# A small GpSimd add on a new scratch column, placed ahead of each accumulating DMA that builds the low half of a weight tile

A Trainium2 kernel in raw Bass, reviewed for correctness before it was run.

## The reference

~~~python
import jax, jax.numpy as jnp
from jax import lax
import numpy as np
D_MODEL = 1024
BATCH = 1
SEQ = 512
DEPTH = 1
DEC_BATCH = 1
DEC_SEQ = 32
PAST_LEN = 256
CHUNK = 64
N_META = 16
D_CONV = D_MODEL
CONV_K = 31
N_HEADS = 16
HEAD_DIM = D_MODEL // N_HEADS
D_ATTN = N_HEADS * HEAD_DIM
D_FF = 4 * D_MODEL
Q_BLOCK = 128
EPS = 1e-6
ATTN_SCALE = HEAD_DIM ** -0.5
OFF_Q = 2 * D_CONV
OFF_K = OFF_Q + D_ATTN
OFF_V = OFF_K + D_ATTN
OFF_G = OFF_V + D_ATTN
D_IN = OFF_G + 2 * D_MODEL
kernel_name = "stickbreak_conformer_hybrid_step"
def _rmsnorm(x, g):
    xf = x.astype(jnp.float32)
    y = xf * lax.rsqrt(jnp.mean(xf * xf, axis=-1, keepdims=True) + EPS)
    return (y * g.astype(jnp.float32)).astype(x.dtype)
def _layernorm(x, g, b):
    xf = x.astype(jnp.float32)
    xc = xf - jnp.mean(xf, axis=-1, keepdims=True)
    var = jnp.mean(xc * xc, axis=-1, keepdims=True)
    y = xc * lax.rsqrt(var + EPS) * g.astype(jnp.float32) + b.astype(jnp.float32)
    return y.astype(x.dtype)
def _in_proj(h, w_in):
    p = h @ w_in
    lead = p.shape[:-1]
    glu = p[..., :D_CONV] * jax.nn.sigmoid(p[..., D_CONV:OFF_Q])
    q = p[..., OFF_Q:OFF_K].reshape(*lead, N_HEADS, HEAD_DIM)
    k = p[..., OFF_K:OFF_V].reshape(*lead, N_HEADS, HEAD_DIM)
    v = p[..., OFF_V:OFF_G].reshape(*lead, N_HEADS, HEAD_DIM)
    return glu, q, k, v, p[..., OFF_G:]
def _conv_branch(ctx, w_dw, b_dw, g_ln, b_ln, w_pw2):
    y = lax.conv_general_dilated(ctx, w_dw[:, None, :].astype(ctx.dtype), window_strides=(1,), padding='VALID',
                                 dimension_numbers=('NWC', 'WIO', 'NWC'), feature_group_count=D_CONV)
    y = y + b_dw
    return jax.nn.silu(_layernorm(y, g_ln, b_ln)) @ w_pw2
def _stick_breaking(q, k, v, q_pos, k_pos):
    z = jnp.einsum('bqhd,bkhd->bhqk', q.astype(jnp.float32), k.astype(jnp.float32)) * ATTN_SCALE
    mask = k_pos[None, :] < q_pos[:, None]
    log_1m = jnp.where(mask, jax.nn.log_sigmoid(-z), 0.0)
    tail = lax.cumsum(log_1m, axis=3, reverse=True) - log_1m
    a = jnp.where(mask, jnp.exp(jax.nn.log_sigmoid(z) + tail), 0.0)
    return jnp.einsum('bhqk,bkhd->bqhd', a, v.astype(jnp.float32)).astype(v.dtype)
def _sb_prompt(q, k, v):
    B, T = q.shape[:2]
    n_blk = -(-T // Q_BLOCK)
    pad = n_blk * Q_BLOCK - T
    q_blocks = jnp.pad(q, ((0, 0), (0, pad), (0, 0), (0, 0)))
    q_blocks = q_blocks.reshape(B, n_blk, Q_BLOCK, N_HEADS, HEAD_DIM).transpose(1, 0, 2, 3, 4)
    k_pos = jnp.arange(T, dtype=jnp.int32)
    starts = jnp.arange(n_blk, dtype=jnp.int32) * Q_BLOCK
    def one_block(args):
        qb, s0 = args
        return _stick_breaking(qb, k, v, s0 + jnp.arange(Q_BLOCK, dtype=jnp.int32), k_pos)
    out = lax.map(one_block, (q_blocks, starts))
    out = out.transpose(1, 0, 2, 3, 4).reshape(B, n_blk * Q_BLOCK, N_HEADS, HEAD_DIM)
    return out[:, :T]
def _merge(conv_out, attn_out, gates, w_out):
    g_conv = jax.nn.sigmoid(gates[..., :D_MODEL])
    g_attn = jax.nn.sigmoid(gates[..., D_MODEL:])
    mixed = g_conv * conv_out + g_attn * attn_out.reshape(*attn_out.shape[:-2], D_ATTN)
    return mixed @ w_out
def _mlp(x, g, w_up, w_down):
    h = _rmsnorm(x, g)
    return jnp.square(jax.nn.relu(h @ w_up)) @ w_down
def _prompt_layer(x, g_mix, w_in, w_dw, b_dw, g_ln, b_ln, w_pw2, w_out, g_mlp, w_up, w_down):
    glu, q, k, v, gates = _in_proj(_rmsnorm(x, g_mix), w_in)
    ctx = jnp.pad(glu, ((0, 0), (CONV_K - 1, 0), (0, 0)))
    conv_out = _conv_branch(ctx, w_dw, b_dw, g_ln, b_ln, w_pw2)
    attn_out = _sb_prompt(q, k, v)
    x = x + _merge(conv_out, attn_out, gates, w_out)
    x = x + _mlp(x, g_mlp, w_up, w_down)
    return x, k, v, glu[:, -(CONV_K - 1):]
def _sample_layer(x, meta_x, cache_k, cache_v, cache_conv,
                  g_mix, w_in, w_dw, b_dw, g_ln, b_ln, w_pw2, w_out, g_mlp, w_up, w_down):
    B, S, _ = x.shape
    P = cache_k.shape[1]
    glu, q, k, v, gates = _in_proj(_rmsnorm(x, g_mix), w_in)
    ctx = jnp.concatenate([cache_conv.astype(glu.dtype), glu], axis=1)
    conv_out = _conv_branch(ctx, w_dw, b_dw, g_ln, b_ln, w_pw2)
    kv_meta = _rmsnorm(meta_x, g_mix) @ w_in[:, OFF_K:OFF_G]
    k_meta = jnp.broadcast_to(kv_meta[:, :D_ATTN].reshape(1, N_META, N_HEADS, HEAD_DIM), (B, N_META, N_HEADS, HEAD_DIM))
    v_meta = jnp.broadcast_to(kv_meta[:, D_ATTN:].reshape(1, N_META, N_HEADS, HEAD_DIM), (B, N_META, N_HEADS, HEAD_DIM))
    k_all = jnp.concatenate([k_meta.astype(k.dtype), cache_k.astype(k.dtype), k], axis=1)
    v_all = jnp.concatenate([v_meta.astype(v.dtype), cache_v.astype(v.dtype), v], axis=1)
    L = N_META + P + S
    q_pos = N_META + P + jnp.arange(S, dtype=jnp.int32)
    attn_out = _stick_breaking(q, k_all, v_all, q_pos, jnp.arange(L, dtype=jnp.int32))
    x = x + _merge(conv_out, attn_out, gates, w_out)
    x = x + _mlp(x, g_mlp, w_up, w_down)
    return x, k, v, ctx[:, -(CONV_K - 1):]
def setup_inputs(seed: int = 0) -> dict:
    key = jax.random.key(seed)
    ks = jax.random.split(key, 20)
    nrm = jax.random.normal
    f32 = jnp.float32
    return {
        "x_prompt": nrm(ks[0], (BATCH, SEQ, D_MODEL), f32),
        "x_sample": nrm(ks[1], (DEC_BATCH, DEC_SEQ, D_MODEL), f32),
        "cache_k": nrm(ks[2], (DEPTH, DEC_BATCH, PAST_LEN, N_HEADS, HEAD_DIM), f32),
        "cache_v": nrm(ks[3], (DEPTH, DEC_BATCH, PAST_LEN, N_HEADS, HEAD_DIM), f32),
        "cache_conv": 0.5 * nrm(ks[4], (DEPTH, DEC_BATCH, CONV_K - 1, D_CONV), f32),
        "meta": nrm(ks[5], (N_META, D_MODEL), f32),
        "g_mix": 1.0 + 0.1 * nrm(ks[6], (DEPTH, D_MODEL), f32),
        "w_in": nrm(ks[7], (DEPTH, D_MODEL, D_IN), f32) * D_MODEL ** -0.5,
        "w_dw": nrm(ks[8], (DEPTH, CONV_K, D_CONV), f32) * CONV_K ** -0.5,
        "b_dw": 0.02 * nrm(ks[9], (DEPTH, D_CONV), f32),
        "g_ln_conv": 1.0 + 0.1 * nrm(ks[10], (DEPTH, D_CONV), f32),
        "b_ln_conv": 0.02 * nrm(ks[11], (DEPTH, D_CONV), f32),
        "w_pw2": nrm(ks[12], (DEPTH, D_CONV, D_MODEL), f32) * D_CONV ** -0.5,
        "w_out": nrm(ks[13], (DEPTH, D_MODEL, D_MODEL), f32) * D_MODEL ** -0.5,
        "g_mlp": 1.0 + 0.1 * nrm(ks[14], (DEPTH, D_MODEL), f32),
        "w_up": nrm(ks[15], (DEPTH, D_MODEL, D_FF), f32) * D_MODEL ** -0.5,
        "w_down": nrm(ks[16], (DEPTH, D_FF, D_MODEL), f32) * D_FF ** -0.5,
        "g_final": 1.0 + 0.1 * nrm(ks[17], (D_MODEL,), f32),
    }
def reference(x_prompt, x_sample, cache_k, cache_v, cache_conv, meta, g_mix, w_in, w_dw, b_dw,
              g_ln_conv, b_ln_conv, w_pw2, w_out, g_mlp, w_up, w_down, g_final):
    assert x_sample.shape[1] <= CHUNK
    B = x_prompt.shape[0]
    meta_p = jnp.broadcast_to(meta.astype(x_prompt.dtype)[None], (B, N_META, D_MODEL))
    xp = jnp.concatenate([meta_p, x_prompt], axis=1)
    xs = x_sample
    meta_x = meta.astype(x_sample.dtype)
    kp, vp, cp, ks_, vs_, cs_ = [], [], [], [], [], []
    for l in range(DEPTH):
        layer_w = (g_mix[l], w_in[l], w_dw[l], b_dw[l], g_ln_conv[l], b_ln_conv[l],
                   w_pw2[l], w_out[l], g_mlp[l], w_up[l], w_down[l])
        xp, k_l, v_l, c_l = _prompt_layer(xp, *layer_w)
        kp.append(k_l); vp.append(v_l); cp.append(c_l)
        xs, k_l, v_l, c_l = _sample_layer(xs, meta_x, cache_k[l], cache_v[l], cache_conv[l], *layer_w)
        ks_.append(k_l); vs_.append(v_l); cs_.append(c_l)
        if l + 1 < DEPTH:
            meta_x = _prompt_layer(meta_x[None], *layer_w)[0][0]
    y_prompt = _rmsnorm(xp, g_final)[:, N_META:]
    y_sample = _rmsnorm(xs, g_final)
    new_k_prompt = jnp.stack(kp)
    new_v_prompt = jnp.stack(vp)
    new_conv_prompt = jnp.stack(cp)
    new_k_sample = jnp.stack(ks_)
    new_v_sample = jnp.stack(vs_)
    new_conv_sample = jnp.stack(cs_)
    return (y_prompt, y_sample, new_k_prompt, new_v_prompt, new_conv_prompt, new_k_sample, new_v_sample, new_conv_sample)
_drawn_inputs = setup_inputs
def setup_inputs(seed=0):
    import zlib
    import numpy as np
    out = dict(_drawn_inputs(seed))
    spreads = {}
    factors = {'b_dw': 4.637, 'b_ln_conv': 8.0}
    for name, (base, spread) in spreads.items():
        noise = np.random.default_rng([zlib.crc32(name.encode()), seed]).standard_normal(out[name].shape)
        drawn = base * np.exp(spread * noise) if base else spread * noise
        out[name] = __import__('jax').numpy.asarray(drawn.astype(out[name].dtype))
    for name, factor in factors.items():
        out[name] = (out[name] * factor).astype(out[name].dtype)
    return out
~~~

## The kernel before

This version passed the check below.

Parts that the change does not touch are left out, as marked.

~~~python
from contextlib import ExitStack
import concourse.bass as bass
from concourse import mybir
P = 128
ACT = mybir.ActivationFunctionType
ALU = mybir.AluOpType
F32 = mybir.dt.float32
F32R = mybir.dt.float32r
BF16 = mybir.dt.bfloat16
D = 1024
KC = D // P
HEADS, HD = 16, 64
META, SEQ, DEC = 16, 512, 32
PAST = 256
TAPS = 31
PAD = TAPS - 1
FF = 4 * D
EPS = 1e-6
TOK = META + SEQ + DEC
OUTTOK = SEQ + DEC
HALF, HALFO = TOK // 2, OUTTOK // 2
KEYS = 5 * P
NEG = -1e30
LOOP_UNITS = 6
N_LOOP = KC * LOOP_UNITS
RING_LOOP, RING = 3, 4
GROUPS_PER_STAGE = KC // 4
ROUNDS = 4
N_GROUPS = (3 + 2 * ROUNDS) * GROUPS_PER_STAGE
T_Q, T_K, T_KC, T_V, T_VT, T_A, T_B, T_G = range(8)
LOOP_TILES = 8
X_TILES = 5
X_EMPTIED = (3, 2)
FIRST_POST = X_TILES + KC * LOOP_TILES + 1
WARM_UP = 16
KT = [(0, 0, 512, 0), (1, 0, 400, 112), (2, 0, 272, 240), (2, 304, 144, 368)]
LAST, N_LAST = (1, 400), META + DEC
S_CACHE0, S_CACHE1, S_OWN = (2, 272), (2, 448), (1, 416)
BANKS = (0, 2, 1)
BANK_COLS = (512, 448, 480)
S_PV = 448
def build(nc, x_prompt, x_sample, cache_k, cache_v, cache_conv, meta, g_mix, w_in, w_dw, b_dw,
          g_ln_conv, b_ln_conv, w_pw2, w_out, g_mlp, w_up, w_down, g_final,
          y_prompt, y_sample, new_k_prompt, new_v_prompt, new_conv_prompt,
          new_k_sample, new_v_sample, new_conv_sample):
    xp, xs = x_prompt[0], x_sample[0]
    def weight(w, name):
        return w.rearrange("(k p) (n c) -> p k n c", p=P, c=P)
    win_v = weight(w_in[0], "in")
    wpw_v = weight(w_pw2[0], "pw2")
    wout_v = weight(w_out[0], "out")
    wup_v = weight(w_up[0], "up")
    wdown_v = w_down[0].rearrange("(r k p) (n c) -> p r k n c", p=P, k=KC, c=P)
    ck_v = cache_k[0, 0].rearrange("(t p) h d -> p t (h d)", p=P).rearrange("p t (n c) -> p t n c", c=P)
    cv_v = cache_v[0, 0].rearrange("(t p) h d -> p t (h d)", p=P).rearrange("p t (n c) -> p t n c", c=P)
    def rows(o):
        return o[0, 0].rearrange("t h d -> t (h d)").rearrange("t (n c) -> t n c", c=P)
    nkp, nvp, nks, nvs = rows(new_k_prompt), rows(new_v_prompt), rows(new_k_sample), rows(new_v_sample)
    ncp = new_conv_prompt[0, 0].rearrange("t (n c) -> t n c", c=P)
    ncs = new_conv_sample[0, 0].rearrange("t (n c) -> t n c", c=P)
    with ExitStack() as ctx:
        def sb(name, shape, dt=F32, where=ctx):
            return where.enter_context(nc.sbuf_tensor(name, shape, dt))
        def sem(name):
            return ctx.enter_context(nc.semaphore(name))
        w_raw = sb("w_raw", [P, RING, KC, P])
        w_hi = sb("w_hi", [P, RING, KC, P], F32R)
        w_lo = sb("w_lo", [P, RING, KC, P], F32R)
        xT = sb("xT", [P, KC, TOK])
        r_hi = sb("r_hi", [P, KC, TOK], F32R)
        r_lo = sb("r_lo", [P, KC, TOK], F32R)
        ident = sb("ident", [P, P])
        ident_b = sb("ident_b", [P, P], BF16)
        ones = sb("ones", [P, P])
        tri = sb("tri", [P, P], F32R)
        negones = sb("negones", [P, P], F32R)
        own_all = sb("own_all", [P, P], F32R)
        own_own = sb("own_own", [P, P], F32R)
        cache_meta = sb("cache_meta", [P, P], F32R)
        neg_diag = sb("neg_diag", [P, P], BF16)
        neg_last = sb("neg_last", [P, N_LAST], BF16)
        cw = sb("cw", [P, KC, PAD + TAPS])
        vecs = sb("vecs", [P, 6 * KC])
        eps_col = sb("eps_col", [P, 1])
        rstd_tok = sb("rstd_tok", [P, 5])
        rstd = sb("rstd", [P, TOK])
        keys = ExitStack()
        k_hi = sb("k_hi", [P, TOK], F32R, where=keys)
        k_lo = sb("k_lo", [P, TOK], F32R, where=keys)
        keys.close()
        n32 = sb("n32", [P, 2, TOK])
        sq = n32[:].rearrange("p a c -> p (a c)")[:, 0:D]
        S1, S2, CC = slice(0, 400), slice(400, 672), slice(672, 704)
        SUMS = 704
        def ring_end(buf):
            return buf[:, RING_LOOP].rearrange("p k c -> p (k c)")[:, 0:SUMS]
        sums, sums_hi, sums_lo = ring_end(w_raw), ring_end(w_hi), ring_end(w_lo)
        def vec(n, k):
            return vecs[:, n * KC + k:n * KC + k + 1]
        G_MIX, B_DW, G_LN, B_LN, G_MLP, G_FINAL = range(6)
        late = ExitStack()
        u_hi = sb("u_hi", [P, KC, OUTTOK], F32R, where=late)
        u_lo = sb("u_lo", [P, KC, OUTTOK], F32R, where=late)
        late.close()
        mid = ExitStack()
        yconv = sb("yconv", [P, KC, OUTTOK], where=mid)
        mixed = sb("mixed", [P, KC, OUTTOK], where=mid)
        sum_y = sb("sum_y", [P, OUTTOK], where=mid)
        loop = ExitStack()
        vT = sb("vT", [P, KEYS], where=loop)
        ck_tok = sb("ck_tok", [P, 2, P], where=loop)
        start = ExitStack()
        x_tok = sb("x_tok", [P, 5, D], where=start)
        cw_rows = sb("cw_rows", [PAD + TAPS, D], where=start)
        vec_rows = sb("vec_rows", [6 * KC, P], where=start)
        mat_f = sb("mat_f", [P, 5, P], where=start)
        diag = sb("diag", [P, 5, P], where=start)
        start.close()
        qT = sb("qT", [P, OUTTOK], where=loop)
        ckT = sb("ckT", [P, 2 * P], where=loop)
        a_sb = sb("a_sb", [P, TOK], where=loop)
        gate_b = sb("gate_b", [P, TOK], where=loop)
        sp = sb("sp", [P, 3, 512], where=loop)
        ez = sb("ez", [P, 3, 512], where=loop)
        sp_hi = sb("sp_hi", [P, 3, 512], F32R, where=loop)
        sp_lo = sb("sp_lo", [P, 3, 512], F32R, where=loop)
        heads2 = (sp, ez)
        kT = sb("kT", [P, KEYS], where=loop)
        v_tok = sb("v_tok", [P, 5, P], where=loop)
        k_tok = sb("k_tok", [P, 5, P], where=loop)
        glu_tok = sb("glu_tok", [92, P], where=loop)
        cv_tok = sb("cv_tok", [P, 2, P], where=loop)
        CTX_CACHE = PAD + META + SEQ
        CTX_S = CTX_CACHE + PAD
        CONV_COLS = CTX_S + DEC - META - PAD
        conv_in = sb("conv_in", [P, CTX_S + DEC], where=loop)
        acc = sb("acc", [P, 2, CONV_COLS], where=loop)
        cw_cur = sb("cw_cur", [P, PAD + TAPS], where=loop)
        bdw_cur = sb("bdw_cur", [P, 1], where=loop)
        gate_a = sb("gate_a", [P, OUTTOK], where=loop)
        q_hi = sb("q_hi", [P, OUTTOK], F32R, where=loop)
        q_lo = sb("q_lo", [P, OUTTOK], F32R, where=loop)
        loop.close()
        post = ExitStack()
        gate_c = sb("gate_c", [P, KC, OUTTOK], where=post)
        part = sb("part", [P, 2, OUTTOK], where=post)
        sum_sq = sb("sum_sq", [P, OUTTOK], where=post)
        rows_back = ExitStack()
        y_tok = sb("y_tok", [P, 5, D], where=rows_back)
        rows_back.close()
        s_hi = sb("s_hi", [P, KC, OUTTOK], F32R, where=post)
        s_lo = sb("s_lo", [P, KC, OUTTOK], F32R, where=post)
        post.close()
        mid.close()
        dense = ctx.enter_context(nc.psum_tensor("dense", [P, 2, 2, 512], F32))
        z = ctx.enter_context(nc.psum_tensor("z", [P, 3, 512], F32))
        pv = ctx.enter_context(nc.psum_tensor("pv", [P, 512], F32))
        x_loaded = [sem(f"x_loaded{t}") for t in range(X_TILES)]
        rows_loaded = sem("rows_loaded")
        raw_loop = [sem(f"raw_loop{n}") for n in range(LOOP_UNITS)]
        raw_post = [sem(f"raw_post{n}") for n in range(4)]
        ck_loaded, cv_loaded = sem("ck_loaded"), sem("cv_loaded")
        hi_done = sem("hi_done")
        lo_done = [sem(f"lo_done{n}") for n in range(RING)]
        tile_done = sem("tile_done")
        emptied = [sem("emptied0"), sem("emptied1")]
        consts, mats = sem("consts"), sem("mats")
        rows_turned, rows_kept = sem("rows_turned"), sem("rows_kept")
        sq_done, root_done, diag_done, spread = (sem(n) for n in ("sq_done", "root_done", "diag_done", "spread"))
        sums_step, sums_done, sumshi_done = sem("sums_step"), sem("sums_done"), sem("sumshi_done")
        eps_set, mean_kept = sem("eps_set"), sem("mean_kept")
        ln_step, rstd_done = sem("ln_step"), sem("rstd_done")
        n32_done, nhi_done, r_ready = sem("n32_done"), sem("nhi_done"), sem("r_ready")
        cur_done = sem("cur_done")
        r_ready_pool, qhi_done, khi_done = sem("r_ready_pool"), sem("qhi_done"), sem("khi_done")
        a_kept, gb_abs, gb_exp, gb_ln, gb_log, gb_done = (sem(n) for n in ("a_kept", "gb_abs", "gb_exp", "gb_ln", "gb_log", "gb_done"))
        ga_abs, ga_exp, ga_ln, ga_log, ga_done = (sem(n) for n in ("ga_abs", "ga_exp", "ga_ln", "ga_log", "ga_done"))
        glu_done, tap_done, y_done = sem("glu_done"), sem("tap_done"), sem("y_done")
        q_kept, ckT_kept, k_kept, v_kept = sem("q_kept"), sem("ckT_kept"), sem("k_kept"), sem("v_kept")
        vtok_kept, ktok_kept, glutok_kept = sem("vtok_kept"), sem("ktok_kept"), sem("glutok_kept")
        z_scored, abs_done, exp_done, log_done = sem("z_scored"), sem("abs_done"), sem("exp_done"), sem("log_done")
        sp_done, sphi_done, splo_done = sem("sp_done"), sem("sphi_done"), sem("splo_done")
        cum_done, prob_done, pv_done = sem("cum_done"), sem("prob_done"), sem("pv_done")
        mix_s_done, mix_done, gates_done = sem("mix_s_done"), sem("mix_done"), sem("gates_done")
        kv_out = sem("kv_out")
        sumy_done, mean_done, centred, ysq_done, ssum_done = (sem(n) for n in ("sumy_done", "mean_done", "centred", "ysq_done", "ssum_done"))
        var_done, u_done, silu_done, s_ready = (sem(n) for n in ("var_done", "u_done", "silu_done", "s_ready"))
        m_done, mhi_done, m_ready = (sem(n) for n in ("m_done", "mhi_done", "m_ready"))
        x2sq_done, x2sum_done, ss2_done = (sem(n) for n in ("x2sq_done", "x2sum_done", "ss2_done"))
        h2_ready, u32_done, uhi_done, u_ready = (sem(n) for n in ("h2_ready", "u32_done", "uhi_done", "u_ready"))
        fin_done = sem("fin_done")
        xg_done, turned, half_kept = sem("xg_done"), sem("turned"), sem("half_kept")
        y_by_dve, y_by_act, y_out = sem("y_by_dve"), sem("y_by_act"), sem("y_out")
        zeroed = sem("zeroed")
        POOL_LOWS = (3, 6)
        def lows_before(k):
            by_pool = sum(c < k for c in POOL_LOWS)
            return k - by_pool, by_pool
        def tile(i, t):
            return X_TILES + LOOP_TILES * i + t
        LOOP_USES = N_LOOP // RING_LOOP
        def lows_of_loop(i, u):
            return 16 * ((LOOP_UNITS // RING_LOOP) * i + u // RING_LOOP + 1)
        def lows_of_post(g, n):
            return 16 * ((LOOP_USES if n < RING_LOOP else 0) + g + 1)
        UNIT_TILE = (T_Q, T_K, T_V, T_A, T_B, T_G)
        def emptied_at(g, n):
            return X_EMPTIED[n % 2] + 2 * g + n // 2 + 1
        def psum2(slot, half):
            return dense[:, slot, :, 0:half]
        def cols2(ap, half):
            return ap.rearrange("p (h c) -> p h c", c=half)
        block = ctx.enter_context(nc.Block())
        @block.sync
        def _(sync):
            for t, dst, src in ((0, x_tok[0:META, 0, :], meta), (0, x_tok[META:P, 0, :], xp[0:P - META]),
                                (1, x_tok[:, 1, :], xp[P - META:2 * P - META]), (2, x_tok[:, 2, :], xp[2 * P - META:3 * P - META]),
                                (3, x_tok[:, 3, :], xp[3 * P - META:4 * P - META]),
                                (4, x_tok[0:META, 4, :], xp[4 * P - META:SEQ]), (4, x_tok[META:META + DEC, 4, :], xs)):
                sync.dma_start(dst, src).then_inc(x_loaded[t], 16)
            for n, v in enumerate((g_mix, b_dw, g_ln_conv, b_ln_conv, g_mlp)):
                sync.dma_start(vec_rows[n * KC:(n + 1) * KC, :], v[0].rearrange("(k p) -> k p", p=P)).then_inc(rows_loaded, 16)
            sync.dma_start(vec_rows[5 * KC:, :], g_final.rearrange("(k p) -> k p", p=P)).then_inc(rows_loaded, 16)
            sync.dma_start(cw_rows[0:PAD, :], cache_conv[0, 0]).then_inc(rows_loaded, 16)
            sync.dma_start(cw_rows[PAD:, :], w_dw[0]).then_inc(rows_loaded, 16)
            BASE = [2 * KC, 3 * KC, 4 * KC, 0, KC, 6 * KC]
            def loads(i, first):
                for u in range(LOOP_UNITS):
                    if not (first and u < RING_LOOP):
                        sync.wait_ge(lo_done[u % RING_LOOP], lows_of_loop(i, u) - 16)
                    sync.dma_start(w_raw[:, u % RING_LOOP], win_v[:, :, bass.ds(BASE[u] + i, 1), :].rearrange("p k n c -> p k (n c)")).then_inc(raw_loop[u], 16)
                    if u == 0:
                        if not first:
                            sync.wait_ge(ckT_kept, i)
                        sync.dma_start(ck_tok[:], ck_v[:, :, bass.ds(i, 1), :].rearrange("p t n c -> p t (n c)")).then_inc(ck_loaded, 16)
                    if u == 5:
                        if not first:
                            sync.wait_ge(pv_done, i)
                        sync.dma_start(cv_tok[:], cv_v[:, :, bass.ds(i, 1), :].rearrange("p t n c -> p t (n c)")).then_inc(cv_loaded, 16)
            loads(0, True)
            with sync.Fori(1, KC) as i:
                loads(i, False)
            for n in range(4):
                if n < RING_LOOP:
                    sync.wait_ge(lo_done[n], 16 * LOOP_USES)
                if n == RING_LOOP:
                    sync.wait_ge(splo_done, 4 * HEADS)
                sync.dma_start(w_raw[:, n], win_v[:, :, 5 * KC + n, :]).then_inc(raw_loop[n] if n < RING_LOOP else raw_post[n], 16)
            def load_group(g, view):
                for n in range(4):
                    sync.wait_ge(lo_done[n], lows_of_post(g, n) - 16)
                    sync.dma_start(w_raw[:, n], view(n)).then_inc(raw_post[n], 16)
            load_group(1, lambda n: win_v[:, :, 5 * KC + 4 + n, :])
            for first_group, view in ((2, wpw_v), (4, wout_v)):
                with sync.Fori(0, 2) as j:
                    load_group(first_group + j, lambda n: view[:, :, bass.ds(4 * j + n, 1), :].rearrange("p k n c -> p k (n c)"))
            with sync.Fori(0, 2) as rr:
                with sync.Fori(0, 4) as j:
                    load_group(6 + 8 * rr + j, lambda n: wup_v[:, :, bass.ds(16 * rr + 4 * j + n, 1), :].rearrange("p k n c -> p k (n c)"))
                for half in range(2):
                    with sync.Fori(0, 2) as j:
                        load_group(10 + 2 * half + 8 * rr + j, lambda n: wdown_v[:, bass.ds(2 * rr + half, 1), :, bass.ds(4 * j + n, 1), :].rearrange("p r k n c -> p (r k) (n c)"))
            for t, done, count in ((0, y_by_dve, 2), (2, y_by_act, 2), (1, y_by_dve, 4), (3, y_by_act, 4)):
                sync.wait_ge(done, count)
                sync.dma_start(y_prompt[0, t * P:(t + 1) * P, :], y_tok[:, t, :]).then_inc(y_out, 16)
            sync.wait_ge(y_by_dve, 5)
            sync.wait_ge(y_by_act, 5)
            sync.dma_start(y_sample[0], y_tok[0:DEC, 4, :]).then_inc(y_out, 16)
            sync.wait_ge(y_out, 16 * 5)
        @block.gpsimd
        def _(pool):
            pool.memset(ident[:], 0.0).then_inc(consts, 1)
            pool.memset(ones[:], 1.0).then_inc(consts, 1)
            pool.memset(neg_diag[:], 0.0).then_inc(consts, 1)
            pool.memset(neg_last[:], 0.0).then_inc(consts, 1)
            pool.memset(mat_f[:], -1.0).then_inc(consts, 1)
            pool.memset(kT[:, TOK + META:KEYS], 0.0).then_inc(zeroed, 1)
            pool.memset(vT[:, TOK + META:KEYS], 0.0).then_inc(zeroed, 1)
            pool.memset(conv_in[:, 0:PAD], 0.0).then_inc(zeroed, 1)
            pool.memset(sum_y[:], 0.0).then_inc(zeroed, 1)
            done = 5
            def select(ap, pattern, base, mult, fill, op=ALU.is_ge):
                nonlocal done
                pool.wait_ge(consts, done)
                pool.affine_select(out=ap, in_=ap, pattern=pattern, compare_op=op, fill=fill, base=base, channel_multiplier=mult).then_inc(consts, 1)
                done += 1
            select(ident[:], [[-1, P]], 0, 1, 1.0, ALU.not_equal)
            select(neg_diag[:], [[1, P]], -1, -1, NEG)
            select(neg_last[:, 0:META], [[1, META]], -1, -1, NEG)
            neg_own = neg_last[:, META:]
            select(neg_own, [[1, DEC]], META - 1, -1, NEG)
            select(neg_own, [[0, DEC]], META + DEC - 1, -1, 0.0)
            select(neg_own, [[0, DEC]], META + DEC + META - 1, -1, NEG)
            select(neg_own, [[0, DEC]], -META, 1, NEG)
            M0 = META + DEC
            select(mat_f[:, 0, :], [[-1, P]], 0, 1, 0.0)
            select(mat_f[:, 2, :], [[0, P]], M0 - 1, -1, 0.0)
            select(mat_f[:, 3, 0:M0], [[-1, M0]], 0, 1, 0.0)
            select(mat_f[:, 3, 0:M0], [[0, M0]], M0 - 1, -1, 0.0)
            select(mat_f[:, 3, M0:P], [[0, P - M0]], M0 - 1, -1, 0.0)
            select(mat_f[:, 3, M0:P], [[1, P - M0]], M0 - 1, -1, -1.0)
            select(mat_f[:, 4, :], [[1, P]], -M0, 0, 0.0)
            pool.wait_ge(consts, done)
            pool.tensor_copy(ident_b[:], ident[:]).then_inc(mats, 1)
            for n, m in enumerate((tri, negones, own_all, own_own, cache_meta)):
                pool.tensor_copy(m[:], mat_f[:, n, :]).then_inc(mats, 1)
            def low(u, s):
                pool.wait_ge(hi_done, u + 1)
                pool.dma_start(w_lo[:, s].bitcast(F32), w_raw[:, s], accum_op=ALU.add).then_inc(lo_done[s], 16)
            low(0, 0)
            low(1, 1)
            for k in POOL_LOWS:
                pool.wait_ge(nhi_done, k + 1)
                pool.tensor_tensor(r_lo[:, k, :], n32[:, k % 2, :], r_hi[:, k, :].bitcast(F32), ALU.subtract).then_inc(r_ready_pool, 1)
            low(2, 2)
            with pool.Fori(1, N_LOOP // RING_LOOP) as j:
                for s in range(RING_LOOP):
                    low(RING_LOOP * j + s, s)
            with pool.Fori(0, N_GROUPS) as g:
                for s in range(RING):
                    low(N_LOOP + RING * g + s, s)
        @block.tensor
        def _(pe):
            def claim(slot, n):
                pe.wait_ge(emptied[slot], n)
            def passes(wslot, slot, m_hi, m_lo, c0, half, k):
                for n, (w, m) in enumerate(((w_hi, m_hi), (w_hi, m_lo), (w_lo, m_hi))):
                    for h in range(2):
                        mm = nc.tensor.matmul(dense[:, slot, h, 0:half], w[:, wslot, k, :], m[:, k, c0 + h * half:c0 + (h + 1) * half],
                                              start=(k == 0 and n == 0), stop=(k == KC - 1 and n == 2))
                return mm
            def dense_unit(wslot, slot, m_hi, m_lo, c0, half, chunk_ready=None):
                for k in range(KC):
                    if chunk_ready is not None:
                        pe.wait_ge(chunk_ready[0], chunk_ready[1] + k)
                    mm = passes(wslot, slot, m_hi, m_lo, c0, half, k)
                mm.then_inc(tile_done, 1)
            pe.wait_ge(consts, 2)
            for _ in range(WARM_UP):
                nc.tensor.matmul(z[:, 0, 0:P], ones[:], ones[:], start=True, stop=True)
            pe.wait_ge(consts, 6)
            for t in range(X_TILES):
                n = P if t < 4 else META + DEC
                pe.wait_ge(x_loaded[t], 32 if t in (0, 4) else 16)
                if t >= 2:
                    claim(t % 2, t // 2)
                for k in range(KC):
                    mm = nc.tensor.transpose(dense[:, t % 2, k // 4, (k % 4) * P:(k % 4) * P + n], x_tok[0:n, t, k * P:(k + 1) * P], ident[0:n, 0:n])
                mm.then_inc(tile_done, 1)
            pe.wait_ge(rows_loaded, 16 * 8)
            for k in range(KC):
                nc.tensor.transpose(z[:, 0, k * 61:(k + 1) * 61], cw_rows[:, k * P:(k + 1) * P], ident[0:61, 0:61])
            nc.tensor.transpose(z[:, 1, 0:6 * KC], vec_rows[:], ident[0:6 * KC, 0:6 * KC]).then_inc(rows_turned, 1)
            for t in range(X_TILES):
                n = P if t < 4 else META + DEC
                pe.wait_ge(diag_done, t + 1)
                dst = z[:, 2, t * P:(t + 1) * P] if t < 4 else pv[:, 0:n]
                mm = nc.tensor.matmul(dst, ones[0:n, :], diag[0:n, t, 0:n], start=(t in (0, 4)), stop=True, skip_group_check=True)
            mm.then_inc(spread, 1)
            pe.wait_ge(rows_kept, 2)
            for _ in range(WARM_UP):
                nc.tensor.matmul(z[:, 0, 0:P], ones[:], ones[:], start=True, stop=True)
            pe.wait_ge(mats, 6)
            def scores(i, hh, first=False):
                r = slice(hh * HD, (hh + 1) * HD)
                if hh == 0:
                    pe.wait_ge(ckT_kept, i + 1)
                    pe.wait_ge(q_kept, i + 1)
                    pe.wait_ge(k_kept, i + 1)
                def score(bank, off, keys, q0, q1, start=False):
                    return nc.tensor.matmul(z[:, bank, off:off + q1 - q0], keys, qT[r, q0:q1], start=start, stop=False, skip_group_check=True)
                def score_split(bank, off, j, q0, start=False):
                    for n, (kp, qp) in enumerate(((k_hi, q_hi), (k_hi, q_lo), (k_lo, q_hi))):
                        nc.tensor.matmul(z[:, bank, off:off + SEQ - q0], kp[r, j * P:(j + 1) * P], qp[r, q0:SEQ], start=(start and n == 0), stop=False, skip_group_check=True)
                def mask(bank, off, m):
                    return nc.tensor.matmul(z[:, bank, off:off + m.shape[1]], ident_b[:], m, start=False, stop=False, skip_group_check=True)
                score(*S_CACHE0, ckT[r, 0:P], SEQ, OUTTOK, start=True)
                score(*S_CACHE1, ckT[r, P:2 * P], SEQ, OUTTOK)
                score_split(0, 0, 0, 0, start=True)
                mask(0, 0, neg_diag[:, META:P]).then_inc(z_scored, 1)
                for j in (2, 3):
                    bank, off, _, q0 = KT[j]
                    score_split(bank, off, j, q0)
                    mm = mask(bank, off, neg_diag[:])
                mm.then_inc(z_scored, 1)
                if hh == 0 and not first:
                    pe.wait_ge(mix_s_done, i)
                bank, off, _, q0 = KT[1]
                score_split(bank, off, 1, q0, start=True)
                mask(bank, off, neg_diag[:])
                score(*LAST, kT[r, 4 * P:5 * P], SEQ - META, OUTTOK)
                mask(*LAST, neg_last[:]).then_inc(z_scored, 1)
            def cumulate(head):
                pe.wait_ge(splo_done, 4 * head + 4)
                def add(m, dst, n, parts, src):
                    for part_ in parts:
                        mm = nc.tensor.matmul(z[:, dst[0], dst[1]:dst[1] + n], m[:], part_[src], start=False, stop=False, skip_group_check=True)
                    return mm
                def own(m, dst, n, src):
                    return add(m, dst, n, (sp_hi, sp_lo), (slice(None), src[0], slice(src[1], src[1] + n)))
                def summed(m, dst, n, src):
                    return add(m, dst, n, (sums_hi, sums_lo), (slice(None), src))
                n1, n2, n3 = (KT[j][2] for j in (1, 2, 3))
                own(tri, (0, 0), SEQ, (0, 0))
                own(tri, (2, 0), BANK_COLS[2], (2, 0))
                own(tri, (1, 0), n1, (1, 0))
                own(own_own, LAST, N_LAST, LAST)
                own(negones, (2, n2 - n3), n3 + DEC, KT[3][0:2])
                for cache in (S_CACHE0, S_CACHE1):
                    own(own_all, (2, cache[1] - META), N_LAST, LAST)
                summed(negones, (0, SEQ - n1), n1, S1)
                summed(negones, (1, n1 - n2), n2, S2)
                summed(cache_meta, S_OWN, DEC, CC).then_inc(cum_done, 1)
            def values(i, first=False):
                both = [(slice(hh * HD, (hh + 1) * HD), heads2[hh]) for hh in range(2)]
                pe.wait_ge(vtok_kept, i + 1)
                pe.wait_ge(cv_loaded, 16 * (i + 1))
                if not first:
                    pe.wait_ge(mix_done, i)
                pe.wait_ge(prob_done, 3 * (2 * i + 1) + 3)
                for n, (bank, off, cols, q0) in enumerate(KT):
                    for r, prob in both:
                        nc.tensor.matmul(pv[r, q0:SEQ], v_tok[:, n, r], prob[:, bank, off:off + cols], start=(n == 0), stop=False, skip_group_check=True)
                for r, prob in both:
# ... lines 425 to 521 left out
            for h in range(2):
                mm = nc.tensor.matmul(z[:, h, 0:HALFO], ones[:], sum_y[:, h * HALFO:(h + 1) * HALFO], start=True, stop=True)
            mm.then_inc(mean_done, 1)
            for f in (4, 5):
                gate_conv(f)
            pe.wait_ge(ssum_done, KC)
            for h in range(2):
                mm = nc.tensor.matmul(z[:, h, 0:HALFO], ones[:], sum_sq[:, h * HALFO:(h + 1) * HALFO], start=True, stop=True)
            mm.then_inc(var_done, 1)
            for f in (6, 7):
# ... lines 532 to 539 left out
            for h in range(2):
                mm = nc.tensor.matmul(z[:, h, 0:HALFO], ones[:], n32[:, 1, h * HALFO:(h + 1) * HALFO], start=True, stop=True)
            mm.then_inc(ss2_done, 1)
            for n in range(1, 4):
# ... lines 544 to 575 left out
            for t in range(5):
                n = P if t < 4 else DEC
                mm = nc.tensor.matmul(dense[0:n, 1, 0, t:t + 1], n32[:, 1, t * P:t * P + n], ones[:, 0:1], start=(t == 0), stop=True, skip_group_check=True)
            mm.then_inc(ss2_done, 1)
        @block.scalar
        def _(act):
# ... lines 582 to 596 left out
            LAST_TOK = META + DEC
# ... lines 598 to 790 left out
            def up(g, f, n, half):
                U = 2 * KC * ((g0 - 6) // 8) + f
# ... lines 793 to 843 left out
        def _(dve):
# ... lines 845 to 876 left out
            def conv(i, taps):
                for k in taps:
# ... lines 879 to 881 left out
                    else:
                        dve.wait_ge(tap_done, TAPS * i + k - 1)
                        nc.vector.scalar_tensor_tensor(dst, src, w, dst, ALU.mult, ALU.add).then_inc(tap_done, 1)
            def gate_mix(i):
                mixed_cur = mixed[:, bass.ds(i, 1), :].rearrange("p n c -> p (n c)")
# ... lines 887 to 893 left out
            def conv_end(i):
                y_cur = yconv[:, bass.ds(i, 1), :].rearrange("p n c -> p (n c)")
                dve.wait_ge(tap_done, TAPS * (i + 1))
                nc.vector.scalar_tensor_tensor(y_cur[:, 0:SEQ], acc[:, 0, 0:SEQ], bdw_cur[:, 0:1], acc[:, 1, 0:SEQ], ALU.add, ALU.add)
                nc.vector.scalar_tensor_tensor(y_cur[:, SEQ:], acc[:, 0, CONV_COLS - DEC:], bdw_cur[:, 0:1], acc[:, 1, CONV_COLS - DEC:], ALU.add, ALU.add).then_inc(y_done, 1)
                dve.wait_ge(y_done, i + 1)
                nc.vector.tensor_tensor(sum_y[:], sum_y[:], y_cur, ALU.add).then_inc(sumy_done, 1)
            CONV = [range(a, b) for a, b in ((0, 8), (8, 11), (11, 12), (12, 13), (13, 16), (16, 24), (24, 27), (27, 28), (28, 29), (29, TAPS))]
            def turn(i, prev=None):
# ... lines 903 to 906 left out
                def softplus_sum(head, n, hh):
                    sp = heads2[hh]
                    b, c = BANKS[n], BANK_COLS[BANKS[n]]
                    dve.wait_ge(log_done, 3 * head + n + 1)
                    nc.vector.scalar_tensor_tensor(sp[:, b, 0:c], z[:, b, 0:c], 0.0, sp[:, b, 0:c], ALU.max, ALU.add).then_inc(sp_done, 1)
                def softplus_low(head, n, hh):
                    sp = heads2[hh]
# ... lines 914 to 918 left out
                def tile_sums(head, hh):
                    sp = heads2[hh]
                    dve.wait_ge(sp_done, 3 * head + 3)
                    nc.vector.tensor_copy(sums[:, S2.start:S2.start + n2 - n3], sp[:, 2, 0:n2 - n3])
                    nc.vector.tensor_tensor(sums[:, S2.stop - n3:S2.stop], sp[:, 2, n2 - n3:n2], sp[:, 2, o3:o3 + n3], ALU.add)
                    nc.vector.tensor_tensor(sums[:, CC], sp[:, 2, S_CACHE0[1]:S_CACHE0[1] + DEC], sp[:, 2, S_CACHE1[1]:S_CACHE1[1] + DEC], ALU.add)
                    nc.vector.tensor_copy(sums[:, 0:n1 - n2], sp[:, 1, 0:n1 - n2]).then_inc(sums_step, 1)
                    dve.wait_ge(sums_step, 2 * head + 1)
                    last = sums[:, S2.stop - META:S2.stop]
                    nc.vector.tensor_tensor(last, last, sp[:, 1, LAST[1]:LAST[1] + META], ALU.add).then_inc(sums_step, 1)
                    dve.wait_ge(sums_step, 2 * head + 2)
                    nc.vector.tensor_tensor(sums[:, n1 - n2:n1], sp[:, 1, n1 - n2:n1], sums[:, S2], ALU.add).then_inc(sums_done, 1)
                def sums_low(head):
                    dve.wait_ge(sumshi_done, head + 1)
# ... lines 933 to 994 left out
            for k in range(KC + 1):
                if k < KC:
                    nc.vector.tensor_tensor(yconv[:, k, :], yconv[:, k, :], rstd[:, 0:OUTTOK], ALU.subtract).then_inc(centred, 1)
                if k >= 1:
                    dve.wait_ge(ysq_done, k)
                    if k >= 2:
                        dve.wait_ge(ssum_done, k - 1)
                    nc.vector.tensor_tensor(sum_sq[:], sum_sq[:], part[:, (k - 1) % 2, :], ALU.add).then_inc(ssum_done, 1)
            dve.wait_ge(rstd_done, 2)
            for k in range(KC + 1):
# ... lines 1005 to 1009 left out
            with dve.Fori(2, 4) as g:
                for n in range(4):
# ... lines 1012 to 1019 left out
                    dve.wait_ge(emptied[n % 2], emptied_at(g, n))
                    nc.vector.tensor_tensor(n32[:, n % 2, 0:OUTTOK], part[:, n % 2, :], mixed[:, fs, :].rearrange(flat), ALU.add).then_inc(m_done, 1)
                    dve.wait_ge(mhi_done, f + 1)
                    nc.vector.tensor_tensor(r_lo[:, fs, 0:OUTTOK].rearrange(flat), n32[:, n % 2, 0:OUTTOK], r_hi[:, fs, 0:OUTTOK].rearrange(flat).bitcast(F32), ALU.subtract)\
                        .then_inc(m_ready, 1)
            def residual(tile_n, slot, x_cur):
                dve.wait_ge(tile_done, tile_n)
                nc.vector.tensor_tensor(cols2(x_cur, HALFO), psum2(slot, HALFO), cols2(x_cur, HALFO), ALU.add).then_inc(emptied[slot], 1)
            def add_square(count):
                dve.wait_ge(x2sq_done, count)
                nc.vector.tensor_tensor(n32[:, 1, 0:OUTTOK], n32[:, 1, 0:OUTTOK], n32[:, 0, 0:OUTTOK], ALU.add).then_inc(x2sum_done, 1)
            dve.wait_ge(m_ready, KC)
            nc.vector.memset(n32[:, 1, :], 0.0).then_inc(mean_kept, 1)
# ... lines 1033 to 1043 left out
            def up(g, g0, n, half):
                f = 4 * (g - g0) + n
                U = 2 * KC * ((g0 - 6) // 8) + f
# ... lines 1047 to 1084 left out
_INS = ["x_prompt", "x_sample", "cache_k", "cache_v", "cache_conv", "meta", "g_mix", "w_in", "w_dw", "b_dw",
        "g_ln_conv", "b_ln_conv", "w_pw2", "w_out", "g_mlp", "w_up", "w_down", "g_final"]
_OUTS = [(1, SEQ, D), (1, DEC, D), (1, 1, META + SEQ, HEADS, HD), (1, 1, META + SEQ, HEADS, HD), (1, 1, PAD, D),
         (1, 1, DEC, HEADS, HD), (1, 1, DEC, HEADS, HD), (1, 1, PAD, D)]
def kernel(**inputs):
# ... lines 1090 to 1094 left out
    for name in _INS:
        a = _np.ascontiguousarray(inputs[name])
        arrays[f"in_{name}_dram"] = a
        args.append(nc.dram_tensor(f"in_{name}_dram", a.shape, mybir.dt.from_np(a.dtype), kind="ExternalInput").ap())
    for n, shape in enumerate(_OUTS):
        args.append(nc.dram_tensor(f"out_{n}_dram", shape, F32, kind="ExternalOutput").ap())
# ... lines 1101 to 1104 left out
~~~

## The change

The change gives GpSimd a one-column compute instruction in `low`, after the wait for the rounded weight half and before the SWDGE accumulate DMA. The instruction adds a column of `ones` to itself into a new [P, 1] buffer, `tick`, whose value nothing uses. Semaphore counts, DMA order and weight data are meant to stay as they were, so all outputs should be unchanged.

~~~diff
--- before.py
+++ after.py
@@ -81,8 +81,9 @@
         neg_last = sb("neg_last", [P, N_LAST], BF16)
         cw = sb("cw", [P, KC, PAD + TAPS])
         vecs = sb("vecs", [P, 6 * KC])
         eps_col = sb("eps_col", [P, 1])
+        tick = sb("tick", [P, 1])
         rstd_tok = sb("rstd_tok", [P, 5])
         rstd = sb("rstd", [P, TOK])
         keys = ExitStack()
         k_hi = sb("k_hi", [P, TOK], F32R, where=keys)
@@ -305,8 +306,9 @@
             for n, m in enumerate((tri, negones, own_all, own_own, cache_meta)):
                 pool.tensor_copy(m[:], mat_f[:, n, :]).then_inc(mats, 1)
             def low(u, s):
                 pool.wait_ge(hi_done, u + 1)
+                pool.tensor_tensor(tick[:], ones[:, 0:1], ones[:, 0:1], ALU.add)
                 pool.dma_start(w_lo[:, s].bitcast(F32), w_raw[:, s], accum_op=ALU.add).then_inc(lo_done[s], 16)
             low(0, 0)
             low(1, 1)
             for k in POOL_LOWS:
~~~

## The check

The check is the build for the chip, then a run in the instruction-level simulator with its race detector on. The run must end, and the outputs must be finite and agree with the reference within bounds. The ways it can end:

A. it passes
B. a data race: two accesses to the same memory (SBUF, PSUM or DRAM) that nothing orders, a PSUM bank conflict among them
C. a semaphore race: a wait that different increments can meet, or an increment or clear that is not ordered with a wait and can change what the wait sees
D. deadlock or hang: instructions wait on each other for ever, whether the build finds the cycle, the simulator stops, or the run times out
E. NaN or inf turns up in an output or on the way
F. wrong values: finite, but they differ from the reference by more than the check allows
G. a read of memory that was never written or still holds another tile's data, or an access out of bounds
H. the build refuses the kernel: no space, an operand or instruction that the hardware rules do not allow, or a check of the builder such as low-precision accumulation
I. the chip stops the program with an error

## The review, before the run

**`tick`, written 136 times.** The only new writer is `pool.tensor_tensor(tick[:], ones[:, 0:1], ones[:, 0:1], ALU.add)`, and nothing reads the result. `low` is called 3 times up front, 15 × 3 = 45 times in the first `Fori`, and 22 × 4 = 88 times in the second. That makes 136 writes to the same 4 bytes on each of 128 partitions.

What must be found is the order between consecutive writes. The instruction has no `then_inc`. The closest pair is `low(0, 0)` and `low(1, 1)`, with only one DMA issue and `pool.wait_ge(hi_done, 2)` between them. ScalarE raises `hi_done` after rounding unit 1, whose raw load is one of the first three and waits for no `lo_done`. That increment therefore carries nothing about the first `tick` write.

Later trips have a longer chain: DMA u, `lo_done`, reload of the raw slot, `hi_done` for u + 3. It starts from a DMA issued after the add, which is not proof that the add completed. It also spans three units, so neighbouring writes stay uncovered.

What remains is Pool program order. On silicon each Q7 core handles its own 16 partitions in order, so the bytes would be harmless. The check asks whether its race detector accepts program order on one engine.

The kernel suggests that it does not. Same-engine dependences are guarded throughout: `pool.wait_ge(consts, done)` before every in-place select, `tap_done` between taps, and the `gb_abs`/`gb_exp`/`gb_ln`/`gb_log` chain.

The most telling case is `dve.wait_ge(m_ready, KC)` before `nc.vector.memset(n32[:, 1, :], 0.0)`. The last earlier reader of that buffer is VectorE's own `r_lo` subtraction, so this is a same-engine write-after-read that is still given a wait. The unsynchronised overwrites visible are those on TensorE, such as the warm-up matmuls, whose PSUM writes land in issue order. `tick` is an unguarded Pool overwrite with no such exemption shown.

**`ones`.** GpSimd writes it once, with a `consts` increment. The selects wait for `consts` of at least 5 before any `low`, so the read is ordered and initialised. All other uses are reads. Safe.

**Accumulating DMA.** `pool.wait_ge(hi_done, u + 1)` still precedes it in the Pool stream. The add touches neither `w_lo` nor `w_raw`. Safe.

**Semaphore counts.** The add increments nothing. `lo_done` still rises by 16 per use, so `lows_of_loop` and `lows_of_post` are unchanged. No new wait exists, so no new cycle can form.

**Space.** The fixed tensors take about 111,512 bytes per partition and `n32` brings that to 115,992. The mid tensors reach 152,984 and the loop tensors peak at about 211,888. The post layout peaks at about 211,736. The Trainium skill's SBUF page gives about 208 KiB usable. Four more bytes, or a padded slot, fit in roughly 900 spare.

**Overlays.** `tick` is allocated before all the stacked regions, so they shift together. `start` ends about 2 KiB before `kT`, so the early memsets of `kT` and `conv_in` still miss `x_tok` and `mat_f`.

**Legality.** The operands are fp32 [P, 1] in SBUF, with the same positional form as the existing Pool `tensor_tensor` for `r_lo`. No PSUM operand is involved. Safe.

**Port sharing.** The add reads SBUF through the interface shared with VectorE. That can only delay one of the two engines.

**Numerics.** 1 + 1 = 2 is finite and unused. Outputs cannot move.

The place that deserves the least trust is the repeated, unsignalled write of `tick`. A detector that wants completion before an overwrite reports it at the second `low`; one that accepts in-order writes on one engine passes the kernel.

A 0.36, B 0.57, C 0.01, D 0.02, E 0.005, F 0.01, G 0.005, H 0.015, I 0.005

Forecast: B

## The result

The version failed with a data race.

~~~text
RaceCondition: Single-core race (core 0)
WRITE(tick) without proper synchronization with prior op WRITE(tick) which is Pool instruction #35, but this WRITE is only synchronized with Pool instructions through #28.
Prior Instruction I-548 :  PL TensorTensor wait:S[hi_done]>=1 out=[dt.float32@tick_set:[[1, 128], [1, 1]]] in=[dt.float32@ones_set:[[128, 128], [1, 1]], dt.float32@ones_set:[[128, 128], [1, 1]]] op=AluOpType.add 
Current Instruction I-551 :  PL TensorTensor wait:S[hi_done]>=2 out=[dt.float32@tick_set:[[1, 128], [1, 1]]] in=[dt.float32@ones_set:[[128, 128], [1, 1]], dt.float32@ones_set:[[128, 128], [1, 1]]] op=AluOpType.add 
~~~

## The repair

A later version passed the same check. Against the failing version:

~~~diff
--- before.py
+++ after.py
@@ -76,19 +76,18 @@
         negones = sb("negones", [P, P], F32R)
         own_all = sb("own_all", [P, P], F32R)
         own_own = sb("own_own", [P, P], F32R)
         cache_meta = sb("cache_meta", [P, P], F32R)
         neg_diag = sb("neg_diag", [P, P], BF16)
         neg_last = sb("neg_last", [P, N_LAST], BF16)
         cw = sb("cw", [P, KC, PAD + TAPS])
         vecs = sb("vecs", [P, 6 * KC])
         eps_col = sb("eps_col", [P, 1])
-        tick = sb("tick", [P, 1])
         rstd_tok = sb("rstd_tok", [P, 5])
         rstd = sb("rstd", [P, TOK])
         keys = ExitStack()
         k_hi = sb("k_hi", [P, TOK], F32R, where=keys)
         k_lo = sb("k_lo", [P, TOK], F32R, where=keys)
         keys.close()
         n32 = sb("n32", [P, 2, TOK])
         sq = n32[:].rearrange("p a c -> p (a c)")[:, 0:D]
         S1, S2, CC = slice(0, 400), slice(400, 672), slice(672, 704)
@@ -299,21 +298,23 @@
             select(mat_f[:, 3, 0:M0], [[-1, M0]], 0, 1, 0.0)
             select(mat_f[:, 3, 0:M0], [[0, M0]], M0 - 1, -1, 0.0)
             select(mat_f[:, 3, M0:P], [[0, P - M0]], M0 - 1, -1, 0.0)
             select(mat_f[:, 3, M0:P], [[1, P - M0]], M0 - 1, -1, -1.0)
             select(mat_f[:, 4, :], [[1, P]], -M0, 0, 0.0)
             pool.wait_ge(consts, done)
             pool.tensor_copy(ident_b[:], ident[:]).then_inc(mats, 1)
             for n, m in enumerate((tri, negones, own_all, own_own, cache_meta)):
                 pool.tensor_copy(m[:], mat_f[:, n, :]).then_inc(mats, 1)
+            behind = pool.alloc_register("behind")
+            pool.reg_mov(behind, 0)
             def low(u, s):
                 pool.wait_ge(hi_done, u + 1)
-                pool.tensor_tensor(tick[:], ones[:, 0:1], ones[:, 0:1], ALU.add)
+                pool.reg_add(behind, behind, 0)
                 pool.dma_start(w_lo[:, s].bitcast(F32), w_raw[:, s], accum_op=ALU.add).then_inc(lo_done[s], 16)
             low(0, 0)
             low(1, 1)
             for k in POOL_LOWS:
                 pool.wait_ge(nhi_done, k + 1)
                 pool.tensor_tensor(r_lo[:, k, :], n32[:, k % 2, :], r_hi[:, k, :].bitcast(F32), ALU.subtract).then_inc(r_ready_pool, 1)
             low(2, 2)
             with pool.Fori(1, N_LOOP // RING_LOOP) as j:
                 for s in range(RING_LOOP):
~~~

## Which parts matter

Each of these was run through the same check:

- only the part of the repair at lines 308 to 310 (from `def low(u, s):`) of the failing version: passed the check

## Why

The fault is the line the change puts into `low`: `pool.tensor_tensor(tick[:], ones[:, 0:1], ones[:, 0:1], ALU.add)`. It writes the same `[P, 1]` buffer on every call and carries no `then_inc`. No wait between the first two calls proves its completion.

The message names the first two calls. The prior instruction waits for `hi_done` at 1, which is `u + 1` in `low(0, 0)`. The current one waits for `hi_done` at 2, which is `u + 1` in `low(1, 1)`. Between them in Pool order stand the accumulating DMA of `low(0, 0)` and the second call's wait on `hi_done`.

The wait on `hi_done` cannot supply the order. Pool does not signal that semaphore for `tick`. The raw loads of the first three units skip the `lo_done` wait through `if not (first and u < RING_LOOP)`, so they do not depend on anything Pool did in `low(0, 0)`. When the second add starts, the detector has proof of Pool completions only through #28, while the first write is #35. It reports write after write on `tick`. Pool program order alone did not satisfy it.

The rest of the Pool stream obeys this rule. The selects signal `consts`, and each new select first does `pool.wait_ge(consts, done)`. The two existing `tensor_tensor` calls for `r_lo` signal `r_ready_pool` and write different chunks `k`.

The repair replaces the add with `pool.reg_add(behind, behind, 0)`, on a register set up just above by `alloc_register` and `reg_mov`. This works on a register and writes no SBUF. With the only writer of `tick` gone, no pair of accesses to `tick` remains to be ordered. That is a cure: the conflicting accesses are removed, not hidden from the check.

The run of the part from `def low(u, s):` alone passed. That part must bring the register set-up with it, since `reg_add` needs `behind`. Removing the declaration `tick = sb("tick", [P, 1])` is thus not needed for passing. It only frees a buffer that nothing uses any more.

Another repair would keep the add, give it a `then_inc` on a semaphore of its own and wait for the previous count before the next add. Dropping the add altogether would also restore the earlier Pool stream, which passed. The first of these was not run.

Some points stay open. The tool does not explain the numbering behind #28 and #35; if each call counts as one, seven back from the first add, past the six `tensor_copy` calls, is the last select, which `pool.wait_ge(consts, done)` covers. Whether later pairs of `tick` writes would also be reported is not shown, because the run stopped at the first pair. Nor is it shown whether `reg_add` has the same effect on timing as the add it replaces.

## On a chip

Probably only the checker objects. Every write puts the same 1 + 1 into `tick` and no line reads it, so the order of two writes cannot change any output; this rests on the code. The Trainium skill's "GPSIMD Engine Reference" adds that a Pool core serves the same 16 partitions in each instruction and starts the next one after finishing its own share, but no chip run is shown.

## The review in hindsight

The review was right, and it named the pair the tool reported: it said a strict detector "reports it at the second `low`". The deciding step was to look for an increment that could prove the first add complete. It found that the add has none and that unit 1's raw load waits for no `lo_done`, so the `hi_done` wait carries nothing about the first write.

It then judged the detector's rule for one engine from the passing kernel, citing the `consts` waits before each select and `dve.wait_ge(m_ready, KC)` before the memset of `n32[:, 1, :]`. That was inference about the tool, and the 0.36 left on A showed it as such. The run settled it: program order on Pool was not accepted. No step that carried the forecast went wrong; the chain it gave for later trips, to `hi_done` for u + 3, fits the three-slot ring of the loop, while the later groups use four slots.

## What to carry to other kernels

A compute instruction on a buffer is a memory access even when added only as a filler: if it writes a fixed scratch buffer each time it is called, each write must be ordered after the one before it. In this check, program order on GpSimd did not count as that order; it takes a wait that proves the completion, or an explicit drain. When a new compute line has no `then_inc`, find the next access to its output on any engine, its own included. If the value is not needed, an operation that touches no memory avoids the question, as the register add did here.
